# A change to a kernel

A Trainium2 kernel in Tile. Each change is traced through the code before it is run; then its result is given, and at the end why.

## The inputs

From the reference program:

~~~python
D_MODEL = 1024
BATCH = 1
SEQ = 512
DEPTH = 1
DEC_BATCH = 8
DEC_SEQ = 16
PAST_LEN = 128
CHUNK = 64
D_FF = 2816
N_HEADS = 16
N_KV_HEADS = 4
HEAD_DIM = 64
GROUP = N_HEADS // N_KV_HEADS
WINDOW = 128
WIN_CHUNKS = WINDOW // CHUNK
BAND = (WIN_CHUNKS + 1) * CHUNK
ATTN_Q = N_HEADS * HEAD_DIM
ATTN_KV = N_KV_HEADS * HEAD_DIM
SCALE = HEAD_DIM ** -0.5
HG_HEADS = 8
HG_DK = 128
HG_DV = D_MODEL // HG_HEADS
HG_FDIM = HG_HEADS * HG_DK
HG_IDIM = HG_HEADS * HG_DV
HG_BLOCK = 16
LOG_F_FLOOR = -60.0
LRU_WIDTH = D_MODEL
LRU_BLOCKS = 16
LRU_BW = LRU_WIDTH // LRU_BLOCKS
CONV_WIDTH = 4
LRU_C = 8.0
SPLIT_SIZES = (ATTN_Q, ATTN_KV, ATTN_KV, HG_FDIM, HG_FDIM, HG_IDIM, HG_IDIM, LRU_WIDTH, LRU_WIDTH, D_MODEL, D_MODEL, D_MODEL)
IN_COLS = ATTN_Q + 2 * ATTN_KV + 2 * HG_FDIM + 2 * HG_IDIM + 2 * LRU_WIDTH + 3 * D_MODEL
EPS = 1e-6
NEG = -1e30
kernel_name = "hybrid_streaming_swa_hgrn2_rglru_step"
_first_inputs = setup_inputs
_narrow_inputs = setup_inputs
~~~

The reference program's inputs, by name, type and shape:

~~~text
x_prompt: float32 [1, 512, 1024]
x_sample: float32 [8, 16, 1024]
cache_attn_k: float32 [1, 8, 128, 4, 64]
cache_attn_v: float32 [1, 8, 128, 4, 64]
state_hgrn: float32 [1, 8, 8, 128, 128]
state_conv: float32 [1, 8, 3, 1024]
state_lru: float32 [1, 8, 1024]
norm_ffn1: float32 [1, 1024]
w_ffn1_up: float32 [1, 1024, 5632]
w_ffn1_down: float32 [1, 2816, 1024]
norm_mix: float32 [1, 1024]
w_in: float32 [1, 1024, 10752]
q_norm: float32 [1, 64]
k_norm: float32 [1, 64]
attn_sinks: float32 [1, 16]
w_attn_o: float32 [1, 1024, 1024]
hgrn_lb_logits: float32 [1, 1024]
hgrn_o_norm: float32 [1, 128]
w_hgrn_o: float32 [1, 1024, 1024]
conv_w: float32 [1, 4, 1024]
conv_b: float32 [1, 1024]
lru_w_a: float32 [1, 16, 64, 64]
lru_b_a: float32 [1, 1024]
lru_w_x: float32 [1, 16, 64, 64]
lru_b_x: float32 [1, 1024]
lru_lambda: float32 [1, 1024]
w_lru_o: float32 [1, 1024, 1024]
w_out: float32 [1, 1024, 1024]
norm_ffn2: float32 [1, 1024]
w_ffn2_up: float32 [1, 1024, 5632]
w_ffn2_down: float32 [1, 2816, 1024]
~~~

## The kernel

This version passes the check below. Parts that the changes do not touch are left out, as marked.

~~~python
from contextlib import ExitStack
import concourse.bass as bass
import concourse.tile as tile
from concourse import mybir
from concourse._compat import with_exitstack
from concourse.masks import make_identity
F32 = mybir.dt.float32
F32R = mybir.dt.float32r
I32 = mybir.dt.int32
U8 = mybir.dt.uint8
AF = mybir.ActivationFunctionType
ALU = mybir.AluOpType
AX = mybir.AxisListType
P = 128
TP = 512
TS = 128
T = TP + TS
HT = T // 2
NT = T // P
D = 1024
KD = D // P
FF = 2816
NB = 8
SB = TS // NB
EPS = 1e-6
NEG = -1e30
AHEAD = (0, 1, 1, 1, 1, 2, 2, 4)
TABLES = {
# ... lines 29 to 35 left out
ANY_TABLE = (AF.Copy, AF.Identity, AF.Square)
class View:
    __slots__ = ("buf", "key", "steps", "proto")
    def __init__(self, buf, key=None, steps=(), proto=None):
        self.buf, self.key, self.steps = buf, key, steps
        self.proto = buf.proto() if proto is None else proto
    def _then(self, f):
        return View(self.buf, self.key, (*self.steps, f), f(self.proto))
    def __getitem__(self, ix):
        return self._then(lambda a: a[ix])
    def r(self, pattern, **sizes):
        return self._then(lambda a: a.rearrange(pattern, **sizes))
    def bc(self, axis, *shape):
        return self._then(lambda a: a.unsqueeze(axis).to_broadcast(list(shape)))
    def cast(self, dt):
        return self._then(lambda a: a.bitcast(dt))
    def at(self, key):
        return View(self.buf, key, self.steps, self.proto)
    @property
    def n(self):
        n = 1
        for s in self.proto.shape[1:]:
            n *= s
        return n
    @property
    def in_psum(self):
        return self.buf.psum
    def __call__(self):
        a = self.buf.ap
        for f in self.steps:
            a = f(a)
        return a
def ap_of(x):
    return x() if isinstance(x, View) else x
class Slot:
    __slots__ = ("ap", "lo", "hi", "free", "owner", "before", "region", "phase")
    def __init__(self, ap, lo=None, hi=None, region=None, phase=0):
        self.ap, self.lo, self.hi, self.free, self.owner, self.before = ap, lo, hi, 0.0, None, []
        self.region, self.phase = region, phase
    def place(self):
        return self.ap if self.region is None else self.region.tile(self.phase)[:, self.lo - self.region.base:self.hi - self.region.base]
class Region:
    def __init__(self, name, base, n, protos, make):
        self.name, self.base, self.n, self.protos, self.make = name, base, n, protos, make
        self.now, self.tiles = -1, {}
    def tile(self, phase):
        if phase not in self.tiles:
            assert phase > self.now
            self.now = phase
            self.tiles[phase] = self.make(self.name, self.n, phase)
        assert phase == self.now
        return self.tiles[phase]
    def slots(self, phase, at, n, k):
        return [Slot(self.protos[phase][:, a:a + n], self.base + a, self.base + a + n, self, phase)
                for a in range(at, at + n * k, n) if a + n <= self.n or 1 / 0]
class Tag:
    def __init__(self, name, slots, psum=False):
        self.name, self.slots, self.psum = name, slots, psum
        self.queue, self.next = [], 0
class Buf:
    __slots__ = ("tag", "ap", "lastw", "readers", "left", "end", "slot", "psum")
    def __init__(self, tag, ap=None):
        self.tag, self.ap, self.psum = tag, ap, tag is not None and tag.psum
        self.lastw, self.readers = {}, {}
        self.left, self.end, self.slot = 0, 0.0, None
    def proto(self):
        return self.ap if self.tag is None else self.tag.slots[0].ap
    @property
    def v(self):
        return View(self)
    def __getitem__(self, ix):
        return View(self)[ix]
class Op:
    __slots__ = ("alts", "prio", "npred", "succ", "ready", "news", "bufs", "func", "dma", "done", "mode")
class Sched:
    LAT = 0.15
    LAT_PE = 0.24
    LAT_TO_PE = 0.55
    LOAD = 1.35
    TO_R = 0.09
    RESIZE = 0.1
    def __init__(self):
        self.ops, self.tags = [], {}
        self.item, self.seq, self.late = 0, 0, 0.0
    def tag(self, name, slots, psum=False):
        for s in slots:
            for u in self.tags.values():
                v = [v for v in u.slots if s.lo is not None and v.lo is not None and (v.lo < s.hi and s.lo < v.hi or
                     s.region is not None and v.region is s.region and v.phase < s.phase)]
                if v:
                    s.before.append((u, v))
        self.tags[name] = Tag(name, slots, psum)
    def buf(self, tag):
        return Buf(self.tags[tag])
    def op(self, alts, reads=(), writes=(), func=None, dma=0, lag=None, mode=None):
        o = Op()
        o.mode = mode
        o.alts, o.func, o.dma, o.done = alts, func, dma, False
        self.seq += 1
        o.prio = (self.item + self.late) * 1e5 + self.seq if lag is None else (self.item - lag) * 1e5
        o.succ, o.npred, o.ready, o.news, o.bufs = [], 0, 0.0, [], []
        preds = {}
        rd = [(x.buf, x.key) for x in reads if isinstance(x, View)]
        wr = [(x.buf, x.key) for x in writes if isinstance(x, View)]
        def meets(a, b):
            return a is None or b is None or a == b
        for b, k in rd + wr:
            for kk, w in b.lastw.items():
                if meets(k, kk):
                    preds[id(w)] = w
        for b, k in wr:
            for kk, rs in b.readers.items():
                if meets(k, kk):
                    preds.update((id(x), x) for x in rs)
        for b, k in rd:
            b.readers.setdefault(k, []).append(o)
        for b, k in wr:
            if k is None:
                b.lastw, b.readers = {None: o}, {}
            else:
                b.lastw[k], b.readers[k] = o, []
        for b in {id(b): b for b, _ in rd + wr}.values():
            b.left += 1
            o.bufs.append(b)
            if b.tag is not None:
                o.news.append(b)
                if b.left == 1:
                    b.tag.queue.append(b)
        preds.pop(id(o), None)
        for x in preds.values():
            x.succ.append(o)
            o.npred += 1
        self.ops.append(o)
        return o
# ... lines 170 to 196 left out
    def stuck(self):
        o = next(o for o in self.ops if any(b.left for b in o.bufs) and o.npred == 0 and not o.done)
        why = [(b.tag.name, b.tag.next, [s.owner is not None for s in b.tag.slots],
                [(u.name, u.next, len(u.queue)) for s in b.tag.slots for u, _ in s.before if u.next < len(u.queue)])
               for b in o.news if b.slot is None]
        return f"operation {self.ops.index(o)} of {len(self.ops)}, item {o.prio / 1e5:.2f}: {why}"
# ... lines 203 to 206 left out
        loaded, dma_free, mode = "none", 0.0, (True, P)
        tables = dict(TABLES, none=())
        def enlist(o):
            for a in o.alts:
                ready[a[0]][id(o)] = o
# ... lines 212 to 214 left out
        for _ in range(len(self.ops)):
# ... lines 216 to 229 left out
                def key(c):
                    sw = e == "ACT" and c[1].func is not None and c[1].func not in tables[loaded]
                    if e == "PE" and c[1].mode[0] != mode:
                        return c[1].prio + 0.3 * 1e5
                    return c[1].prio + (0.35e5 if sw else 0.0)
# ... lines 235 to 277 left out
def trunk_kernel(ctx: ExitStack, tc: tile.TileContext, A: dict, O: list):
    nc = tc.nc
    S = Sched()
    pool = ctx.enter_context(tc.tile_pool(name="sb", bufs=1))
    psum = ctx.enter_context(tc.tile_pool(name="ps", bufs=1, space=bass.MemoryType.PSUM))
    def sb(name, shape, dt=F32):
        return pool.tile(shape, dt, tag=name, name=name)
    def dve(n, f, aps=0):
        return ("DVE", 0.066 + 1.042e-3 * n + 0.063 * aps, f)
    def act(n, f, aps=0, src=None):
        return ("ACT", 0.1 + 0.833e-3 * n + 0.093 * aps - (0.049 if src is not None and src.in_psum else 0.0), f)
    def pol(n, f):
        return ("POOL", 0.1 + n * 1e-3, f)
    def pick(alts, only):
        return [a for a in alts if only is None or a[0] in only]
    def tt(out, a, b, op, only=None):
        alts = [dve(out.n, lambda: nc.vector.tensor_tensor(out(), a(), b(), op=op))]
        return S.op(pick(alts, only), [a, b], [out])
    def ts(out, a, s1, op0, s2=None, op1=None, only=None):
        def on(eng):
            if op1 is None:
                eng.tensor_scalar(out(), a(), ap_of(s1), None, op0=op0)
            else:
                eng.tensor_scalar(out(), a(), ap_of(s1), ap_of(s2), op0=op0, op1=op1)
        alts = [dve(out.n * (1.0 if a.in_psum else 0.5), lambda: on(nc.vector), isinstance(s1, View) or isinstance(s2, View))]
        return S.op(pick(alts, only), [a, s1, s2], [out])
    def stt(out, a, s, b, op0, op1):
        return S.op([dve(out.n, lambda: nc.vector.scalar_tensor_tensor(out(), a(), ap_of(s), b(), op0=op0, op1=op1),
                         isinstance(s, View))], [a, s, b], [out])
    def fn(out, a, func, scale=1.0, bias=0.0, accum=None):
        aps = isinstance(scale, View) + isinstance(bias, View) + (accum is not None)
        kw = {}
        def f():
            if accum is not None:
                kw["accum_out"] = accum()
            nc.scalar.activation(out(), a(), func, bias=ap_of(bias), scale=ap_of(scale), **kw)
        return S.op([act(out.n, f, aps, a)], [a, scale, bias], [out] + ([accum] if accum is not None else []),
                    func=None if func in ANY_TABLE else func)
    def cp(out, a, only=None):
        alts = [act(out.n, lambda: nc.scalar.copy(out(), a()), 0, a),
                dve(out.n * (1.0 if a.in_psum else 0.5), lambda: nc.vector.tensor_copy(out(), a()))]
        if only is not None and "POOL" in only:
            alts.append(pol(out.n, lambda: nc.gpsimd.tensor_copy(out(), a())))
        return S.op(pick(alts, only), [a], [out])
    def recip(out, a):
        return S.op([dve(6.1 * out.n, lambda: nc.vector.reciprocal(out(), a()))], [a], [out])
    def fill(out, val, only=None):
        alts = [pol(out.n, lambda: nc.gpsimd.memset(out(), val)), dve(out.n, lambda: nc.vector.memset(out(), val))]
        return S.op(pick(alts, only), (), [out])
    def dma(out, a, lag=None, after=(), act=False):
        v = out if isinstance(out, View) else a
        alts = [("SP", 0.47, lambda: nc.sync.dma_start(ap_of(out), ap_of(a)))]
        if act:
            alts = [("ACT", 0.47, lambda: nc.scalar.dma_start(ap_of(out), ap_of(a)))]
        return S.op(alts, [a, *after], [out], dma=v.n * 4 * v.proto.shape[0], lag=lag)
    def mm(calls):
        def cost(o, l, m):
            if l.proto.dtype == F32R:
                return max(0.144, m.n * 0.4583e-3)
            w = o.proto.shape[0]
            if l.proto.shape[0] == 64 and w == P and m.n == 512:
                return 0.45
            return {32: 0.021 + 0.415e-3 * m.n, 64: max(0.112, 0.93e-3 * m.n)}.get(w, max(0.216, 0.011 + m.n / 600.0))
        dur = sum(cost(*c[:3]) for c in calls)
        def f():
            for o, l, m, s, e in calls:
                nc.tensor.matmul(o(), l(), m(), start=s, stop=e)
        modes = [(c[1].proto.dtype == F32R, c[0].proto.shape[0]) for c in (calls[0], calls[-1])]
        return S.op([("PE", dur, f)], [x for c in calls for x in c[1:3]], [c[0] for c in calls], mode=modes)
    def tr(calls):
        def f():
            for o, i, d in calls:
                nc.tensor.transpose(o(), i(), d())
        return S.op([("PE", sum(0.002 + 0.835e-3 * c[0].n for c in calls), f)], [x for c in calls for x in c[1:]], [c[0] for c in calls],
                    mode=[(False, P)] * 2)
    def fixed(name, shape, dt=F32):
        return Buf(None, sb(name, shape, dt))
    RA = fixed("RA", [P, 16, T], F32R)
    RB = fixed("RB", [P, 16, T], F32R)
    RS = fixed("RS", [P, T])
    ident = fixed("ident", [P, P])
    ones = fixed("ones", [P, P], F32R)
    bd64 = fixed("bd64", [P, P], F32R)
    ONEF = fixed("onef", [P, P])
    NPRM = 99
    PRM = fixed("PRM", [P, NPRM])
    DER = fixed("DER", [P, 32])
    EPSC = fixed("EPSC", [P, 1])
    HIST = fixed("HIST", [P, KD, 32])
    CB = fixed("CB", [P, KD, 36])
    SK = fixed("SK", [P, 32])
    NAR = 13864
    AR = sb("AR", [P, NAR])
    NH, NL = fixed("NH", [P, T], F32R), fixed("NL", [P, T], F32R)
    BH, BL = fixed("BH", [P, 2 * P], F32R), fixed("BL", [P, 2 * P], F32R)
    for name, n, dt in (("wr", 3, F32), ("wh", 2, F32R), ("wl", 2, F32R)):
        S.tag(name, [Slot(sb(f"{name}{i}", [P, KD, P], dt)) for i in range(n)])
    for name, n, w in (("pp", 4, 512), ("me", 2, 512), ("ml", 2, 512)):
        S.tag(name, [Slot(psum.tile([P, w], F32, tag=f"{name}{i}", name=f"{name}{i}")) for i in range(n)], True)
    def arena(at, tags, end=NAR):
        for name, n, k in tags:
            S.tag(name, [Slot(AR[:, at + i * n:at + (i + 1) * n], at + i * n, at + (i + 1) * n) for i in range(k)])
            at += n * k
        assert at <= end, (at, end)
    M0 = KD * T
    R_, F_ = RA.v.r("p k t -> p (k t)")(), AR
    types = {"RX": (F32, F32R, F32, F32R), "RY": (F32R, F32, F32R), "RW": (F32, F32R, F32, F32R)}
    def make(name, n, phase):
        return pool.tile([P, n], types[name][phase], tag=name, name=f"{name}{phase}")
    RX, RY, RW = (Region(name, base, n, [R_ if t is F32R else F_ for t in types[name]], make)
                  for name, base, n in (("RX", 100000, M0), ("RY", 200000, 4 * T), ("RW", 300000, 4096)))
    def in_region(region, phase, tags):
        at = 0
        for name, n, k in tags:
            S.tag(name, region.slots(phase, at, n, k))
            at += n * k
    def of_ar(at, n, k):
        assert at + n * k <= NAR
        return [Slot(AR[:, a:a + n], a, a + n) for a in range(at, at + n * k, n)]
    def combos_tags(sfx, ry, rx, at):
        S.tag("vx" + sfx, RW.slots(rx - 1, 0, T, 6) + of_ar(at, T, 4))
        S.tag("vB" + sfx, RX.slots(rx, 0, 2560, 2) + RY.slots(ry, 0, 2560, 1))
        arena(at, [("vS" + sfx, 512, 3), ("vr" + sfx, 1024, 1)])
        in_region(RW, rx, [("vh" + sfx, 512, 4), ("vl" + sfx, 512, 4)])
    F0 = M0 + T + 1024 + 6 * T
    in_region(RX, 0, [("x0", 1024, 4), ("xs", 1024, 1)])
    arena(0, [("X1", M0, 1), ("sq", T, 1), ("pst", 1024, 1), ("fA", T, 2), ("fB", T, 2), ("acc", T, 2)])
    combos_tags("", 0, 1, F0)
    arena(F0, [("nh", T, 3)])
    in_region(RX, 2, [("MG", M0, 1)])
    in_region(RY, 1, [("gx", T, 4)])
    in_region(RW, 2, [("qb", 1024, 2), ("pw", 1024, 2)])
    arena(0, [("ck", 512, 1), ("kc", 1024, 1), ("vc", 512, 2), ("vd", 1280, 1),
              ("kd", T, 4), ("pT", 1792, 1), ("sS", 512, 1), ("sT", 512, 1), ("sO", 256, 1), ("qs", 256, 2), ("ms", 512, 1),
              ("qq", T, 2), ("qt", T, 1), ("qr", T, 1), ("qu", T, 1), ("sm", 16, 4)])
    arena(0, [("lc", T, 3), ("lr", T, 3), ("li", T, 3), ("lt", T, 3), ("la", T, 3),
              ("lg", T, 3), ("bd", 256, 2), ("co", 1024, 1)])
    in_region(RW, 2, [("mgC", T, 6)])
    in_region(RY, 1, [("hA", T, 1), ("hvv", T, 1), ("hQ", T, 2)])
    arena(0, [("hS", T, 1), ("hK", T, 2), ("hV", T, 2), ("hG", T, 1),
              ("hT", T - 12, 2), ("hG2", T, 1), ("hatt", T, 2), ("hatc", 160, 2), ("hin", P, 2), ("hO", T, 1), ("hO2", T, 2), ("hKT", T, 1),
              ("hST", 512, 1), ("hS0", 1024, 2), ("hVb", 512, 1), ("msk", 128, 1)])
    in_region(RW, 2, [("mgB", T, 6)])
    A2 = M0 + 7 * T
    arena(0, [("X2", M0, 1)])
# ... lines 423 to 425 left out
    dram = ctx.enter_context(tc.tile_pool(name="dram", bufs=1, space=bass.MemoryType.DRAM))
    XD = Buf(None, dram.tile([KD, P, T], F32, tag="x_mid", name="x_mid"))
    S.op([("POOL", 0.6, lambda: make_identity(nc, ident.ap))], (), [ident.v])
    fill(ONEF.v, 1.0, only=("DVE",))
    cp(ones.v, ONEF.v, only=("DVE",))
    fill(EPSC.v, EPS, only=("DVE",))
    fill(ONEF[0:64, 64:128], 0.0, only=("DVE",))
    fill(ONEF[64:128, 0:64], 0.0, only=("DVE",))
    cp(bd64.v, ONEF.v, only=("DVE",))
    xp = A["x_prompt"][0].rearrange("(t p) d -> p t d", p=P)
    xs = A["x_sample"].rearrange("b t d -> (b t) d")
    X = S.buf("X1")
    SSQ = fixed("SSQ", [P, 3 * 32])
    ss, rst = SSQ[:, 0:20].r("p (t c) -> p t c", t=NT), SSQ[:, 32:37]
    def xk(m):
        return X.v.r("p (k t) -> p k t", k=KD)[:, m, :].at(m)
    def sv(bs, c):
        return bs[:, c * 256:(c + 1) * 256].at(c)
    def load_x():
        bs = S.buf("xs")
        xin = []
        for c in range(4):
# ... lines 448 to 450 left out
            if c == 0:
                load_params(("norm_ffn1",), 0, 8, lag=13, act=True)
            dma(v, xp[:, :, c * 256:(c + 1) * 256], lag=lag)
            dma(sv(bs, c), xs[:, c * 256:(c + 1) * 256], lag=lag)
            xin.append(v)
        xv = X.v.r("p (k t) -> p k t", k=KD)
        for c in range(4):
            pb = S.buf("ml")
            for h in range(2):
                pa, o = S.buf("me"), slice(h * P, (h + 1) * P)
                tr([(pa[:, t * P:(t + 1) * P], xin[c][:, t, o], ident.v) for t in range(4)])
                cp(xk(2 * c + h)[:, 0:TP], pa.v, only=("DVE", "ACT"))
            tr([(pb[:, h * P:(h + 1) * P], sv(bs, c)[:, h * P:(h + 1) * P], ident.v) for h in range(2)])
            for h in range(2):
                cp(xk(2 * c + h)[:, TP:T], pb[:, h * P:(h + 1) * P], only=("DVE", "ACT"))
                n1.split(2 * c + h, xk(2 * c + h))
        for c in range(4):
            tiles = [xin[c][:, t, :] for t in range(4)] + [sv(bs, c)]
            for t in range(NT):
                j = S.buf("sq")
                fn(j[:, 0:256], tiles[t], AF.Square, accum=ss[:, t, c:c + 1].at((t, c)))
    def first_rstd():
        v, u = SSQ[:, 40:45], SSQ[:, 48:53]
        one = ("DVE",)
# ... lines 475 to 477 left out
        tt(u, rst, rst, ALU.mult, only=one)
# ... lines 479 to 498 left out
        def place():
            ps = S.buf("ml")
            n = r1 - r0
            tr([(ps[:, :n], b[:n, :P], ident[:n, :n])])
            cp(PRM[:, r0:r1].at(r0), ps[:, :n], only=("DVE",))
# ... lines 504 to 506 left out
    G1, GM, G2, CVB, CVW, BA, BX, LAM, LBL, ON, QN, KN = 0, 8, 16, 24, 32, 64, 72, 80, 88, 96, 97, 98
    def prm(c, p0=0, p1=P):
        return PRM[p0:p1, c:c + 1].at(0 if c < 8 else 8)
    N8SP, P8SP, LBC, OML = 0, 8, 16, 24
    def der(c, k=0):
        return DER[:, c + k:c + k + 1]
# ... lines 513 to 516 left out
        one = ("DVE",)
        fn(z, lam, AF.Abs)
        fn(e, z, AF.Exp, scale=-1.0)
        ts(t, e, 2.0, ALU.add, only=one)
        recip(t, t)
        tt(t, e, t, ALU.mult, only=one)
        tt(t2, t, t, ALU.mult, only=one)
# ... lines 524 to 527 left out
        tt(s, s, t, ALU.mult, only=one)
# ... lines 529 to 533 left out
        tt(z, lb, lb, ALU.subtract, only=one)
        fn(e, z, AF.Exp)
        recip(t, e)
        tt(t, e, t, ALU.mult, only=one)
# ... lines 538 to 542 left out
        ps = S.buf("ml")
        tr([(ps[:, m * 32:m * 32 + 32], h[0:32, m * P:(m + 1) * P], ident[0:32, 0:32]) for m in range(KD)])
        cp(HIST.v.r("p m c -> p (m c)"), ps[:, 0:256], only=("DVE",))
    def hv(v):
        return v.r("p (a b) -> p a b", a=2)
    def halves(v, ps):
        return [(hv(v)[:, i, :], p[:, :HT]) for i, p in enumerate(ps)]
    class Norm:
        def __init__(self, row, R, sfx=""):
            self.row, self.R, self.sfx, self.acc = row, R, sfx, None
        def split(self, k, x):
            R, g = self.R, prm(self.row + k)
            fn(R[:, k, :].at(k), x, AF.Copy, scale=g)
            stt(R[:, 8 + k, :].at(8 + k), x, g, R[:, k, :].at(k).cast(F32), ALU.mult, ALU.subtract)
        def add(self, k):
            x = xk(k)
            self.split(k, x)
            s = S.buf(("sq" if self.acc else "acc") + self.sfx)
            fn(s[:, :T], x, AF.Square)
            if self.acc:
                n = S.buf("acc" + self.sfx)
                tt(n.v, self.acc.v, s[:, :T], ALU.add)
                s = n
            self.acc = s
# ... lines 567 to 584 left out
        pss = []
# ... lines 586 to 589 left out
        for i, ps in enumerate(pss):
# ... lines 591 to 595 left out
    def proj(w, r0, nk, c0, R):
        S.item += 1
        wr, wh, wl = S.buf("wr"), S.buf("wh"), S.buf("wl")
        r, h, l = (b[:, :nk, :] for b in (wr, wh, wl))
        dma(r, w[r0:r0 + nk * P, c0:c0 + P].rearrange("(k p) f -> p k f", p=P), lag=4)
        S.op([act(nk * P, lambda: nc.scalar.copy(h(), r())), dve(nk * P * 0.5, lambda: nc.vector.tensor_copy(h(), r()))], [r], [h], lag=2)
        S.op([dve(nk * P, lambda: nc.vector.tensor_tensor(l(), r(), h().bitcast(F32), op=ALU.subtract))], [r, h], [l], lag=1.5)
        ps = [S.buf("pp") for _ in range(2)]
        for k in range(nk):
            mm([(ps[i][:, :HT], a[:, k, :], R[:, o + k, i * HT:(i + 1) * HT].at(o + k), k == 0 and j == 0, k == nk - 1 and j == 2)
                for j, (a, o) in enumerate(((wh, 0), (wh, 8), (wl, 0))) for i in range(2)])
        return ps
    def scaled(tag, ps, late=False):
        b = S.buf(tag)
        for i, (o, p) in enumerate(halves(b.v, ps)):
            if late:
                cp(o, p, only=("ACT", "DVE"))
            else:
                tt(o, p, hv(RS.v)[:, i, :], ALU.mult)
        if late:
            tt(b.v, b.v, RS.v, ALU.mult)
        return b
    def parts(R, k, v):
        cp(R[:, k, :].at(k), v, only=("ACT",))
        tt(R[:, 8 + k, :].at(8 + k), v, R[:, k, :].at(k).cast(F32), ALU.subtract)
    CHUNKS, ASIDE, LATE = ((0, 4), (4, 6), (10, 6), (16, 6)), 0, 4.0
# ... lines 622 to 628 left out
        def x(h, n, q):
            return vs[(h * 2 + q) * 2 + n]
        def put(dst, q, v):
            hi, lo = dst(0, q), dst(1, q)
            cp(hi, v, only=("ACT",))
            tt(lo, v, hi.cast(F32), ALU.subtract)
        def in_r(j):
            return lambda part, q: R[:, 4 * j + 2 * part + q, :].at(4 * j + 2 * part + q)
        def in_b(b):
            return lambda part, q: b[:, (2 * part + q) * T:(2 * part + q + 1) * T].at((part, q))
# ... lines 639 to 649 left out
        def rest():
            for q in range(2):
                put(ops["x11"], q, x(0, 0, q))
            for name, h, n in (("x21", 1, 0), ("x22", 1, 1)):
                for q in range(2):
                    put(ops[name], q, x(h, n, q))
            for q in range(2):
                tt(x(0, 1, q), x(0, 1, q), x(0, 0, q), ALU.subtract)
                put(ops["t1"], q, x(0, 1, q))
        return ops, rest
    def pair(wu, f, ops, sfx):
        S.item += 2
        gr, ur = S.buf("wr"), S.buf("vr" + sfx)
        U = ur.v.r("p (k f) -> p k f", k=KD)
        for v, c0 in ((gr.v, f * P), (U, FF + f * P)):
            dma(v, wu[:, c0:c0 + P].rearrange("(k p) f -> p k f", p=P), lag=6)
        def sub(out, a, b, lag, op=ALU.subtract):
            S.op([dve(out.n, lambda: nc.vector.tensor_tensor(out(), a(), b(), op=op))], [a, b], [out], lag=lag)
        def hi(out, a, lag):
            S.op([act(out.n, lambda: nc.scalar.copy(out(), a()))], [a], [out], lag=lag)
        def half(b):
            return b.v.r("p (k f) -> p k f", k=4)
# ... lines 672 to 676 left out
        def parts_of(name, v, lag):
            h, l = S.buf("vh" + sfx), S.buf("vl" + sfx)
            H, L = half(h), half(l)
            hi(H, v, lag)
            sub(L, v, H.cast(F32), lag - 0.1)
            G[name] = H, L
# ... lines 683 to 692 left out
        def product(w, x):
            (H, L), B, ps = G[w], ops[x], S.buf("pp")
            def of(part, k):
                return B(part, k // 2).r("p (a b) -> p a b", a=2)[:, k % 2, :]
            for q in range(2):
                mm([(ps[:, :HT], a[:, k, :], of(part, k), k == 0 and j == 0, k == 3 and j == 2)
                    for k in (2 * q, 2 * q + 1) for j, (a, part) in enumerate(((H, 0), (H, 1), (L, 0)))])
            return ps[:, :HT]
# ... lines 701 to 708 left out
        ps = product("s1", "t1")
# ... lines 710 to 714 left out
    def ffn(wu, wd, norm, R, H, sfx, done, aside=()):
        ops = None
        for f0, nf in CHUNKS:
            for f in range(nf):
# ... lines 719 to 723 left out
                else:
                    late = not sfx and f < 2
                    g = scaled("fA" + sfx, proj(wu, 0, KD, f * P, R), late)
                    fn(g.v, g.v, AF.Silu)
# ... lines 728 to 736 left out
            for m in range(KD):
                ps = proj(wd, f0 * P, nf, m * P, H)
                for o, p in halves(xk(m), ps):
                    stt(o, p, 0.5, o, ALU.mult, ALU.add)
                if f0 + nf == 22:
                    done(m)
# ... lines 743 to 746 left out
    def spill(m):
        nm.add(m)
        dma(XD[m].at(m), xk(m))
    place = []
    def more_params():
        place.append(load_params(("norm_mix", "norm_ffn2", "conv_b", "conv_w", "lru_b_a", "lru_b_x", "lru_lambda",
                                  "hgrn_lb_logits", "hgrn_o_norm", "q_norm", "k_norm"), 8, NPRM))
    ffn(A["w_ffn1_up"][0], A["w_ffn1_down"][0], G1, RA, RB, "", spill, ((4, more_params), (8, lambda: place[0]())))
    lru_params()
    nm.rstd()
    W = A["w_in"][0]
    (AQ, AK, AV, HQ, HF, HI, HG, LX, LG, GA, GB, GC) = (0, 1024, 1280, 1536, 2560, 3584, 4608, 5632, 6656, 7680, 8704, 9728)
    MG = S.buf("MG")
    def mg(m):
        return MG.v.r("p (k t) -> p k t", k=KD)[:, m, :].at(m)
    def gate(col, m, tag=None):
        g = mg(m) if tag is None else S.buf(tag).v
        for i, (o, p) in enumerate(halves(g, proj(W, 0, KD, col + m * P, RA))):
            tt(o, p, hv(RS.v)[:, i, :], ALU.mult)
        fn(g, g, AF.Sigmoid)
        return g
    def merge(wo, gates, more=None):
        for m in range(KD):
            ps = proj(wo, 0, KD, m * P, RB)
            g = mg(m) if gates is None else gates[m]
            for o, p in halves(g, ps):
                tt(o, p, o, ALU.mult)
            if gates is not None:
                tt(mg(m), mg(m), g, ALU.add)
                if len(gates) < KD:
                    gates.append(more(len(gates)))
    early, pre = [], []
    def branch(m):
        return scaled("gx", proj(W, 0, KD, LX + m * P, RA))
    def attention():
        ck, cv = A["cache_attn_k"][0], A["cache_attn_v"][0]
        sk = A["attn_sinks"][0].rearrange("(m two) -> two m", two=2)
        for h in range(2):
            dma(SK[h * 64:h * 64 + 64, 0:8].at(h), sk[h:h + 1, :].to_broadcast([64, 8]), after=(PRM.v,))
            for b in range(4):
                p0 = b * 32 + h * 16
                dma(SK[p0:p0 + 16, 8:16].at((b, h)), sk[h:h + 1, :].to_broadcast([16, 8]), after=(PRM.v,))
        ts(SK[:, 16:32], SK[:, 0:16], -1.0, ALU.mult, only=("DVE",))
        ms = S.buf("ms")
        mi = S.buf("qt")
        i1, i2 = mi[:, 0:256].cast(I32), mi[:, 256:512].cast(I32)
        v1, v2 = i1.r("p (g t) -> p g t", g=2), i2.r("p (g t) -> p g t", g=2)
        S.op([("POOL", 0.5, lambda: nc.gpsimd.iota(v1(), [[0, 2], [0, P]], base=0, channel_multiplier=1))], (), [v1.at(0)])
        S.op([("POOL", 0.5, lambda: nc.gpsimd.iota(v2(), [[-64, 2], [1, P]], base=0, channel_multiplier=0))], (), [v2.at(1)])
        ts(v1.at(0), v1.at(0), 5, ALU.arith_shift_right, only=("DVE",))
        ts(v2.at(1), v2.at(1), 4, ALU.arith_shift_right, only=("DVE",))
        mv = ms.v.r("p (g c) -> p g c", g=2)
        fill(mv[:, :, 0:P], 0.0)
        tt(mv[:, :, P:], v1.at(0), v2.at(1), ALU.not_equal, only=("DVE",))
        ts(mv[:, :, P:], mv[:, :, P:], NEG, ALU.mult, only=("DVE",))
        qbs, qss, pws = ([S.buf(t) for _ in range(2)] for t in ("qb", "qs", "pw"))
        for b in qbs + qss + pws:
            fill(b.v, 0.0, only=("POOL",))
        def qknorm(ps):
            q, s, r, u = scaled("qq", ps), S.buf("qt"), S.buf("qr"), S.buf("qu")
            rnorm(q, s, r, u, bd64, 64)
            return q, r
        kd = [S.buf("kd") for _ in range(4)]
        ko = S.buf("sT")
        for j in range(2):
            q, r = qknorm(proj(W, 0, KD, AK + j * P, RA))
            for h in range(2):
                a, b = h * 64, h * 64 + 64
                o = 64 - a
                k = kd[2 * j + h]
                stt(k[a:b, :].at(h), q[a:b, :], prm(KN, a, b), r[a:b, :], ALU.mult, ALU.mult)
                dma(k[o:o + 64, :].at(1 - h), k[a:b, :].at(h))
                ps = S.buf("ml")
# ... lines 820 to 825 left out
        V = vd.v.r("p (t g d) -> p t g d", t=NT, g=4)
        for j in range(2):
            q = scaled("qq", proj(W, 0, KD, AV + j * P, RA))
            for t0, t1 in ((0, 4), (4, 5)):
                ps = S.buf("me")
                tr([(ps[:, (t - t0) * P:(t - t0 + 1) * P], q[:, t * P:(t + 1) * P], ident.v) for t in range(t0, t1)])
                cp(V[:, t0:t1, 2 * j:2 * j + 2, :].at((j, t0)), ps[:, :(t1 - t0) * P].r("p (t g d) -> p t g d", t=t1 - t0, g=2), only=("ACT", "DVE"))
# ... lines 833 to 835 left out
        def load_cache(g):
            kc, vc = S.buf("kc"), S.buf("vc")
            dma(vc.v.r("p (b d) -> p b d", b=NB), cv[:, :, g, :].rearrange("b r d -> r b d"))
            for h in range(2):
                c, ps = S.buf("ck"), S.buf("ml")
                for two in range(2):
                    dma(c.v.r("p (b two d) -> p b two d", b=4, two=2)[:, :, two, :].at(two), ck[4 * h:4 * h + 4, :, g, :].rearrange("b r d -> r b d"))
                tr([(ps[:, i * P:(i + 1) * P], c[:, i * P:(i + 1) * P], ident.v) for i in range(4)])
                cp(kc[:, h * 512:(h + 1) * 512].at(h), ps.v, only=("ACT",))
            cache[g] = kc, vc
        def prompt(m, g, qb):
            pT = S.buf("pT")
            for hh in range(2):
                sm = S.buf("sm")
                mx, den, es = sm[:, 0:4], sm[:, 4:8], sm[:, 8:12]
                pw3 = pws[hh].v.r("p (c k) -> p c k", c=4)
                win = {}
                for i in range(2):
                    ps = S.buf("me")
                    calls = []
                    for c in (2 * i, 2 * i + 1):
                        n = hh * 4 + c
                        w = min(n + 1, 3) * 64
                        o = (c % 2) * 192
                        e = 192 if c % 2 == 0 else 256
                        win[c] = ps[:, o:o + w], pw3[:, c, e - w:e].at(c)
                        calls.append((win[c][0], qb[:, n * P:(n + 1) * P], kd[g][:, (n + 1) * 64 - w:(n + 1) * 64], True, True))
                    mm(calls)
                    if hh == 0 and i == 0:
                        red = [(mx[:, c:c + 1].at(i), win[c][0]) for c in range(2)]
                    else:
                        red = [(mx[:, 2 * i:2 * i + 2].at(i), ps[:, 0:384].r("p (c k) -> p c k", c=2))]
                    for a, b in red:
                        S.op([dve(b.n, lambda a=a, b=b: nc.vector.tensor_reduce(a(), b(), AX.X, ALU.max))], [b], [a])
                    mi, di, ei = (x[:, 2 * i:2 * i + 2].at(i) for x in (mx, den, es))
                    ts(mi, mi, -0.125, ALU.mult, SK[:, 16 + m:17 + m], ALU.min, only=("DVE",))
                    fn(ei, mi, AF.Exp, bias=SK[:, m:m + 1])
                    for c in (2 * i, 2 * i + 1):
                        fn(win[c][1], win[c][0], AF.Exp, scale=0.125, bias=mx[:, c:c + 1].at(i), accum=den[:, c:c + 1].at(i))
                    tt(di, di, ei, ALU.add, only=("DVE",))
                    recip(di, di)
                    for c in (2 * i, 2 * i + 1):
                        ts(win[c][1], win[c][1], den[:, c:c + 1].at(i), ALU.mult)
                for i in range(2):
                    w0 = 1 if hh == 0 and i == 0 else 0
                    pt, t = S.buf("ml"), hh * 2 + i
                    tr([(pt[:, (w * 2 + e) * P:(w * 2 + e + 1) * P], pw3[:, 2 * i + e, w * P:(w + 1) * P].at(2 * i + e), ident.v)
                        for w in range(w0, 2) for e in range(2)])
                    cp(pT[:, t * 512 - 256 * (1 - w0):t * 512 + 256].at(t), pt[:, w0 * 256:], only=("ACT", "DVE"))
            po = S.buf("ml")
            def pv_of(k, n):
                src = pT[:, k * 512:k * 512 + n * 256].r("p (c h q) -> p c h q", h=2, q=64)
                mm([(po[h * 64:h * 64 + 64, k * P:(k + n) * P].r("p (c q) -> p c q", q=64), V[:, k, g, :], src[:, :, h, :], k == 0, k == 3)
                    for h in range(2)])
            for k, n in ((0, 2), (2, 2), (1, 2), (3, 1)):
                pv_of(k, n)
            hi, lo = (RB[:, o + m, 0:TP].at(o + m) for o in (0, 8))
            cp(hi, po.v, only=("ACT",))
            tt(lo, po.v, hi.cast(F32), ALU.subtract)
        def sample(m, g, qs):
            kc, vc = cache[g]
            ps = S.buf("me")
            calls = []
            for gg in range(2):
                for b in range(4):
                    calls.append((ps[b * 32:b * 32 + 32, gg * 256:gg * 256 + P], qs[:, gg * P + b * 32:gg * P + b * 32 + 32],
                                  kc[:, (gg * 4 + b) * P:(gg * 4 + b + 1) * P], True, True))
            for gg in range(2):
                calls.append((ps[:, gg * 256 + P:gg * 256 + 256], qs[:, gg * P:(gg + 1) * P], kd[g][:, TP:T], True, True))
            mm(calls)
            s = S.buf("sS")
            sm = S.buf("sm")
            mx, den, es = sm[:, 0:2], sm[:, 4:6], sm[:, 8:10]
            sv = s.v.r("p (g k) -> p g k", g=2)
            tt(s.v, ps.v, ms.v, ALU.add)
            S.op([dve(512, lambda: nc.vector.tensor_reduce(mx(), sv(), AX.X, ALU.max))], [sv], [mx])
            ts(mx, mx, -0.125, ALU.mult, SK[:, 24 + m:25 + m], ALU.min, only=("DVE",))
            fn(es, mx, AF.Exp, bias=SK[:, 8 + m:9 + m])
            for gg in range(2):
                fn(sv[:, gg, :], sv[:, gg, :], AF.Exp, scale=0.125, bias=mx[:, gg:gg + 1], accum=den[:, gg:gg + 1])
            tt(den, den, es, ALU.add, only=("DVE",))
            recip(den, den)
            pt, st = S.buf("ml"), S.buf("sT")
            tr([(pt[:, (w * 2 + gg) * P:(w * 2 + gg + 1) * P], sv[:, gg, w * P:(w + 1) * P], ident.v) for w in range(2) for gg in range(2)])
            cp(st.v, pt.v, only=("ACT", "DVE"))
            po, so, pf = S.buf("ml"), S.buf("sO"), S.buf("ml")
            for gg in range(2):
                c = slice(gg * 64, gg * 64 + 64)
                calls = [(po[:, c], st[:, 256 + gg * P:256 + (gg + 1) * P], V[:, 4, g, :], True, False)]
                for b in range(4):
                    n = gg * 4 + b
                    calls.append((po[b * 32:b * 32 + 32, c], st[:, n * 32:n * 32 + 32], vc[:, n * 64:n * 64 + 64], False, True))
                mm(calls)
            for gg in range(2):
                ts(so[:, gg * P:(gg + 1) * P].r("p (two d) -> p two d", two=2), po[:, gg * 64:gg * 64 + 64].bc(1, P, 2, 64), den[:, gg:gg + 1], ALU.mult)
            tr([(pf[:, gg * P:(gg + 1) * P], so[:, gg * P:(gg + 1) * P], ident.v) for gg in range(2)])
            for h in range(2):
                a, b = h * 64, h * 64 + 64
                src = pf[a:b, 0:256].r("p (b h q) -> p b h q", b=NB, h=2)[:, :, h, :]
                hi, lo = (RB[a:b, o + m, TP:T].at(o + m).r("p (b q) -> p b q", b=NB) for o in (0, 8))
                cp(hi, src, only=("ACT",))
                tt(lo, src, hi.cast(F32), ALU.subtract)
        def query(m):
            q, r = qknorm(proj(W, 0, KD, AQ + m * P, RA))
            qb, qs = qbs[m % 2], qss[m % 2]
            for h in range(2):
                a, b = h * 64, h * 64 + 64
                stt(qb[a:b, :].at(h).r("p (n h q) -> p n h q", n=8, h=2)[:, :, h, :], q[a:b, 0:TP].r("p (n q) -> p n q", n=8), prm(QN, a, b),
                    r[a:b, 0:TP].r("p (n q) -> p n q", n=8), ALU.mult, ALU.mult)
                stt(qs[a:b, :].at(h).r("p (b h q) -> p b h q", b=NB, h=2)[:, :, h, :], q[a:b, TP:T].r("p (b q) -> p b q", b=NB), prm(QN, a, b),
                    r[a:b, TP:T].r("p (b q) -> p b q", b=NB), ALU.mult, ALU.mult)
        query(0)
        load_cache(0)
        gates = iter(range(KD))
        for m in range(KD):
            if m + 1 < KD:
                query(m + 1)
            prompt(m, m // 2, qbs[m % 2])
            sample(m, m // 2, qss[m % 2])
            if m in (1, 3, 5):
                load_cache((m + 1) // 2)
            for _ in range(AHEAD[m]):
                if (n := next(gates, None)) is not None:
                    gate(GA, n)
                else:
                    early.append(branch(len(early)))
        merge(A["w_attn_o"][0], None)
    def smp(v):
        return v[:, TP:T].r("p (b t) -> p b t", b=NB)
    def lru():
        bds = [S.buf("bd") for _ in range(2)]
        for b in bds:
            fill(b.v, 0.0)
        for j in range(4):
            xcs, rs, igs, las, lts = [], [], [], [], []
            for i in range(2):
# ... lines 972 to 978 left out
                xc = S.buf("lc")
                fn(xc.v, y.v, AF.Identity, scale=prm(CVW + 24 + m), bias=prm(CVB + m))
                for t in range(3):
                    s = 3 - t
                    w = prm(CVW + t * 8 + m)
                    stt(xc[:, s:TP], y[:, 0:TP - s], w, xc[:, s:TP], ALU.mult, ALU.add)
                    stt(smp(xc.v)[:, :, s:], smp(y.v)[:, :, :SB - s], w, smp(xc.v)[:, :, s:], ALU.mult, ALU.add)
                    hist = HIST[:, m, 0:24].r("p (b j) -> p b j", b=NB)[:, :, t:]
                    stt(smp(xc.v)[:, :, :s], hist, w, smp(xc.v)[:, :, :s], ALU.mult, ALU.add)
                cp(CB[:, m, 0:3].at(m), y[:, TP - 3:TP], only=("POOL", "DVE"))
                cp(CB[:, m, 3:27].at(m).r("p (b j) -> p b j", b=NB), smp(y.v)[:, :, SB - 3:], only=("POOL", "DVE"))
                r, ig = S.buf("lr"), S.buf("li")
                for h, l, x in ((BH.v, BL.v, bd.v), (NH.v, NL.v, xc.v)):
                    cp(h, x, only=("ACT",))
                    tt(l, x, h.cast(F32), ALU.subtract)
                for w, o, bias in ((0, r, BA), (1, ig, BX)):
                    for q in range(2):
                        ps = S.buf("me")
                        mm([(ps[:, :HT], a[:, w * P:(w + 1) * P], hv(b.v)[:, q, :], a is BH and b is NH, a is BL)
                            for a, b in ((BH, NH), (BH, NL), (BL, NH))])
                        fn(hv(o.v)[:, q, :], ps[:, :HT], AF.Sigmoid, bias=prm(bias + m))
                tt(ig.v, ig.v, xc.v, ALU.mult)
                rs.append(r), igs.append(ig)
            hss = []
            for i in range(2):
# ... lines 1004 to 1042 left out
        more = lambda m: gate(GC, m, "mgC")
# ... lines 1044 to 1046 left out
    def heads(i):
        return [scaled(t, proj(W, 0, KD, c + i * P, RA)) for t, c in (("hA", HF), ("hQ", HQ), ("hvv", HI))]
    def hgrn():
        mk = S.buf("msk")
        M1, BM, PM = mk[:, 0:32], mk[:, 112:116], mk[:, 120:122]
        LV = mk[:, 32:112].cast(U8)
# ... lines 1053 to 1055 left out
        one = ("DVE",)
# ... lines 1057 to 1061 left out
        ts(im, im, 31, ALU.bitwise_and, only=one)
        tt(x, im, il, ALU.bitwise_xor, only=one)
        ts(f0, x, 0.0, ALU.is_equal, only=one)
        ts(f1, x, 1.0, ALU.is_equal, only=one)
        tt(f2, il, im, ALU.is_gt, only=one)
        tt(f1, f1, f2, ALU.mult, only=one)
        tt(M1, f0, f1, ALU.add, only=one)
# ... lines 1069 to 1082 left out
        def flip(out, v):
            for t0, t1 in ((0, 4), (4, 5)):
                ps = S.buf("me")
                tr([(ps[:, (t - t0) * P:(t - t0 + 1) * P], v[:, t * P:(t + 1) * P], ident.v) for t in range(t0, t1)])
                cp(out[:, t0 * P:t1 * P].at(t0), ps[:, :(t1 - t0) * P], only=("ACT",))
        def blocks(v, h):
            return v.r("p (n two h) -> p n two h", two=2, h=h)
        def head(i):
            hf, Q, vv = pre.pop()
            K = S.buf("hK")
            fn(K.v, hf.v, AF.Sigmoid, scale=-1.0)
            fn(hf.v, hf.v, AF.Sigmoid)
            F = hf
# ... lines 1096 to 1157 left out
            KT = S.buf("hKT")
            flip(KT, K)
            ST = S.buf("hST")
# ... lines 1161 to 1201 left out
        more = lambda m: gate(GB, m, "mgB")
# ... lines 1203 to 1213 left out
    X = S.buf("X2")
# ... lines 1215 to 1218 left out
        ps = proj(A["w_out"][0], 0, KD, m * P, RA)
# ... lines 1220 to 1225 left out
    def finish(m):
        y = S.buf("yo")
        for t0, t1 in ((0, 4), (4, 5)):
            ps = S.buf("me")
            tr([(ps[:, (t - t0) * P:(t - t0 + 1) * P], xk(m)[:, t * P:(t + 1) * P], ident.v) for t in range(t0, t1)])
            cp(y[:, t0 * P:t1 * P].at(t0), ps[:, :(t1 - t0) * P])
        dma(yp[:, :, m * P:(m + 1) * P], y[:, 0:TP].r("p (t d) -> p t d", t=4))
        dma(O[1][:, m * P:(m + 1) * P], y[:, TP:T])
# ... lines 1234 to 1236 left out
_INS = ["x_prompt", "x_sample", "cache_attn_k", "cache_attn_v", "state_hgrn", "state_conv", "state_lru",
# ... lines 1238 to 1240 left out
_OUTS = [(512, 1024), (128, 1024), (128, 256), (128, 256), (8, 128, 128), (3, 1024), (1, 1024),
         (128, 256), (128, 256), (8, 8, 128, 128), (24, 1024), (8, 1024)]
_SHAPES = [(1, 512, 1024), (8, 16, 1024), (1, 1, 128, 4, 64), (1, 1, 128, 4, 64), (1, 1, 8, 128, 128), (1, 1, 3, 1024),
           (1, 1, 1024), (1, 8, 16, 4, 64), (1, 8, 16, 4, 64), (1, 8, 8, 128, 128), (1, 8, 3, 1024), (1, 8, 1024)]
def kernel(**inputs):
# ... lines 1246 to 1252 left out
    for name in _INS:
        a = _np.ascontiguousarray(inputs[name])
        arrays[f"in_{name}_dram"] = a
        args[name] = nc.dram_tensor(f"in_{name}_dram", a.shape, _mybir.dt.from_np(a.dtype), kind="ExternalInput").ap()
    for i, shape in enumerate(_OUTS):
        outs.append(nc.dram_tensor(f"out_{i}_dram", shape, _mybir.dt.float32, kind="ExternalOutput").ap())
# ... lines 1259 to 1263 left out
~~~

## The check

Each version is built for the chip and then run in the instruction-level simulator with its race detector on. The run must end, and the outputs must be finite and agree with the reference within bounds. A version can fail by a data race, a semaphore race, a deadlock, NaN or inf, wrong values, a read of memory that it has not written, or a refusal by the build. The simulator fills memory that was never written with NaN and refuses most reads of bytes that still belong to an earlier tile. Tile gives a tile its slot at its first write; tiles of one tag take their slots in the order in which the code first writes them, while other ready work may be reordered; a deadlock over slots is found when the kernel is built. The race detector takes semaphore waits and drains, with what follows from them, as order. Queue order serves between TensorE's matmuls and transposes, except in the row-tile case below; on another engine it does not order a compute instruction's write after an earlier compute instruction's read, whatever the distance. It also counts as data races, when nothing orders them, two engines on one PSUM bank and 32-partition quadrant, reads included; two matmuls from different row tiles of one tiling mode into one bank and quadrant; and two Pool instructions in which different Q7 cores both read or both write the same 16 partitions, the cores being counted from each operand's start partition. A wait on an engine's compute instruction covers its earlier compute instructions. Most reads of SBUF or PSUM bytes last written under another tensor's name are refused, padding included.

## Change 1, to the kernel above

~~~diff
--- before.py
+++ after.py
@@ -335,6 +335,8 @@
             if l.proto.dtype == F32R:
                 return max(0.144, m.n * 0.4583e-3)
             w = o.proto.shape[0]
+            if l.proto.shape[0] == 64 and w == 64:
+                return max(0.054, 0.42e-3 * m.n)
             if l.proto.shape[0] == 64 and w == P and m.n == 512:
                 return 0.45
             return {32: 0.021 + 0.415e-3 * m.n, 64: max(0.112, 0.93e-3 * m.n)}.get(w, max(0.216, 0.011 + m.n / 600.0))
@@ -365,8 +367,8 @@
     EPSC = fixed("EPSC", [P, 1])
     HIST = fixed("HIST", [P, KD, 32])
     CB = fixed("CB", [P, KD, 36])
-    SK = fixed("SK", [P, 32])
-    NAR = 13864
+    SK = fixed("SK", [P, 48])
+    NAR = 13824
     AR = sb("AR", [P, NAR])
     NH, NL = fixed("NH", [P, T], F32R), fixed("NL", [P, T], F32R)
     BH, BL = fixed("BH", [P, 2 * P], F32R), fixed("BL", [P, 2 * P], F32R)
@@ -406,7 +408,7 @@
     arena(F0, [("nh", T, 3)])
     in_region(RX, 2, [("MG", M0, 1)])
     in_region(RY, 1, [("gx", T, 4)])
-    in_region(RW, 2, [("qb", 1024, 2), ("pw", 1024, 2)])
+    in_region(RW, 2, [("qb", 512, 2), ("pw", 1024, 2)])
     arena(0, [("ck", 512, 1), ("kc", 1024, 1), ("vc", 512, 2), ("vd", 1280, 1),
               ("kd", T, 4), ("pT", 1792, 1), ("sS", 512, 1), ("sT", 512, 1), ("sO", 256, 1), ("qs", 256, 2), ("ms", 512, 1),
               ("qq", T, 2), ("qt", T, 1), ("qr", T, 1), ("qu", T, 1), ("sm", 16, 4)])
@@ -782,11 +784,14 @@
         ck, cv = A["cache_attn_k"][0], A["cache_attn_v"][0]
         sk = A["attn_sinks"][0].rearrange("(m two) -> two m", two=2)
         for h in range(2):
-            dma(SK[h * 64:h * 64 + 64, 0:8].at(h), sk[h:h + 1, :].to_broadcast([64, 8]), after=(PRM.v,))
+            for e in range(2):
+                a = (h ^ e) * 64
+                dma(SK[a:a + 64, 0:16].r("p (m e) -> p m e", e=2)[:, :, e].at((h, e, 0)), sk[h:h + 1, :].to_broadcast([64, 8]), after=(PRM.v,))
             for b in range(4):
                 p0 = b * 32 + h * 16
-                dma(SK[p0:p0 + 16, 8:16].at((b, h)), sk[h:h + 1, :].to_broadcast([16, 8]), after=(PRM.v,))
+                dma(SK[p0:p0 + 16, 32:40].at((b, h)), sk[h:h + 1, :].to_broadcast([16, 8]), after=(PRM.v,))
         ts(SK[:, 16:32], SK[:, 0:16], -1.0, ALU.mult, only=("DVE",))
+        ts(SK[:, 40:48], SK[:, 32:40], -1.0, ALU.mult, only=("DVE",))
         ms = S.buf("ms")
         mi = S.buf("qt")
         i1, i2 = mi[:, 0:256].cast(I32), mi[:, 256:512].cast(I32)
@@ -800,7 +805,7 @@
         tt(mv[:, :, P:], v1.at(0), v2.at(1), ALU.not_equal, only=("DVE",))
         ts(mv[:, :, P:], mv[:, :, P:], NEG, ALU.mult, only=("DVE",))
         qbs, qss, pws = ([S.buf(t) for _ in range(2)] for t in ("qb", "qs", "pw"))
-        for b in qbs + qss + pws:
+        for b in qss + pws:
             fill(b.v, 0.0, only=("POOL",))
         def qknorm(ps):
             q, s, r, u = scaled("qq", ps), S.buf("qt"), S.buf("qr"), S.buf("qu")
@@ -859,7 +864,11 @@
                         o = (c % 2) * 192
                         e = 192 if c % 2 == 0 else 256
                         win[c] = ps[:, o:o + w], pw3[:, c, e - w:e].at(c)
-                        calls.append((win[c][0], qb[:, n * P:(n + 1) * P], kd[g][:, (n + 1) * 64 - w:(n + 1) * 64], True, True))
+                        for o in range(2):
+                            h = o ^ (c % 2)
+                            a = slice(h * 64, h * 64 + 64)
+                            calls.append((win[c][0][o * 64:o * 64 + 64, :], qb[a, n * 64:(n + 1) * 64], kd[g][a, (n + 1) * 64 - w:(n + 1) * 64],
+                                          True, True))
                     mm(calls)
                     if hh == 0 and i == 0:
                         red = [(mx[:, c:c + 1].at(i), win[c][0]) for c in range(2)]
@@ -868,8 +877,9 @@
                     for a, b in red:
                         S.op([dve(b.n, lambda a=a, b=b: nc.vector.tensor_reduce(a(), b(), AX.X, ALU.max))], [b], [a])
                     mi, di, ei = (x[:, 2 * i:2 * i + 2].at(i) for x in (mx, den, es))
-                    ts(mi, mi, -0.125, ALU.mult, SK[:, 16 + m:17 + m], ALU.min, only=("DVE",))
-                    fn(ei, mi, AF.Exp, bias=SK[:, m:m + 1])
+                    stt(mi, mi, -0.125, SK[:, 16 + 2 * m:18 + 2 * m], ALU.mult, ALU.min)
+                    tt(ei, mi, SK[:, 2 * m:2 * m + 2], ALU.add)
+                    fn(ei, ei, AF.Exp)
                     for c in (2 * i, 2 * i + 1):
                         fn(win[c][1], win[c][0], AF.Exp, scale=0.125, bias=mx[:, c:c + 1].at(i), accum=den[:, c:c + 1].at(i))
                     tt(di, di, ei, ALU.add, only=("DVE",))
@@ -884,9 +894,9 @@
                     cp(pT[:, t * 512 - 256 * (1 - w0):t * 512 + 256].at(t), pt[:, w0 * 256:], only=("ACT", "DVE"))
             po = S.buf("ml")
             def pv_of(k, n):
-                src = pT[:, k * 512:k * 512 + n * 256].r("p (c h q) -> p c h q", h=2, q=64)
-                mm([(po[h * 64:h * 64 + 64, k * P:(k + n) * P].r("p (c q) -> p c q", q=64), V[:, k, g, :], src[:, :, h, :], k == 0, k == 3)
-                    for h in range(2)])
+                src = pT[:, k * 512:k * 512 + n * 256].r("p (t x q) -> p t x q", x=4, q=64)
+                mm([(po[h * 64:h * 64 + 64, k * P:(k + n) * P].r("p (t e q) -> p t e q", e=2, q=64), V[:, k, g, :],
+                     src[:, :, 1:3, :] if h else src[:, :, 0:4:3, :], k == 0, k == 3) for h in range(2)])
             for k, n in ((0, 2), (2, 2), (1, 2), (3, 1)):
                 pv_of(k, n)
             hi, lo = (RB[:, o + m, 0:TP].at(o + m) for o in (0, 8))
@@ -909,8 +919,8 @@
             sv = s.v.r("p (g k) -> p g k", g=2)
             tt(s.v, ps.v, ms.v, ALU.add)
             S.op([dve(512, lambda: nc.vector.tensor_reduce(mx(), sv(), AX.X, ALU.max))], [sv], [mx])
-            ts(mx, mx, -0.125, ALU.mult, SK[:, 24 + m:25 + m], ALU.min, only=("DVE",))
-            fn(es, mx, AF.Exp, bias=SK[:, 8 + m:9 + m])
+            ts(mx, mx, -0.125, ALU.mult, SK[:, 40 + m:41 + m], ALU.min, only=("DVE",))
+            fn(es, mx, AF.Exp, bias=SK[:, 32 + m:33 + m])
             for gg in range(2):
                 fn(sv[:, gg, :], sv[:, gg, :], AF.Exp, scale=0.125, bias=mx[:, gg:gg + 1], accum=den[:, gg:gg + 1])
             tt(den, den, es, ALU.add, only=("DVE",))
@@ -938,10 +948,9 @@
         def query(m):
             q, r = qknorm(proj(W, 0, KD, AQ + m * P, RA))
             qb, qs = qbs[m % 2], qss[m % 2]
+            stt(qb.v, q[:, 0:TP], prm(QN), r[:, 0:TP], ALU.mult, ALU.mult)
             for h in range(2):
                 a, b = h * 64, h * 64 + 64
-                stt(qb[a:b, :].at(h).r("p (n h q) -> p n h q", n=8, h=2)[:, :, h, :], q[a:b, 0:TP].r("p (n q) -> p n q", n=8), prm(QN, a, b),
-                    r[a:b, 0:TP].r("p (n q) -> p n q", n=8), ALU.mult, ALU.mult)
                 stt(qs[a:b, :].at(h).r("p (b h q) -> p b h q", b=NB, h=2)[:, :, h, :], q[a:b, TP:T].r("p (b q) -> p b q", b=NB), prm(QN, a, b),
                     r[a:b, TP:T].r("p (b q) -> p b q", b=NB), ALU.mult, ALU.mult)
         query(0)
~~~

### Trace

1. The hunks in order.
- `cost`: a new estimate for matmuls with 64 contraction rows and 64 output partitions. It alters only the schedule chosen by `Sched`.
- `SK` grows from `[P, 32]` to `[P, 48]`; `NAR` falls from 13864 to 13824.
- Tag `qb` in `RW` phase 2 shrinks from 1024 to 512 columns per slot; `pw` moves from offset 2048 to 1024.
- Sink DMAs: prompt sinks go to `SK[:, 0:16]` interleaved by `e`, sample sinks to `SK[:, 32:40]`, negatives to 16:32 and 40:48.
- The zero fill of `qbs` is removed.
- Score matmul in `prompt`: one 128-row matmul per window becomes two 64-row, 64-column matmuls into the same `me` tile.
- Softmax statistics: `stt`, `tt`, `fn` with two-column sinks.
- `pv_of`: new views of `pT` and `po` (tag `ml`).
- `sample`: `SK` columns 40+m and 32+m.
- `query`: one `stt` writes all of `qb`.

2. Does the arena still fit? `SK` adds 16·4 = 64 bytes per partition and `AR` loses 40·4 = 160, so the total shrinks by 96 bytes. `F0` = 5120+640+1024+3840 = 10624. In `combos_tags`, `of_ar(10624, 640, 4)` ends at 13184 and `arena` ends at 10624+1536+1024 = 13184. The attention arena sums 512+1024+1024+1280+2560+1792+512+512+256+512+512+1280+640·3+64 = 13760, under 13824. The lru arena is 18·640+512+1024 = 13056. The hgrn arena: 640+1280+1280+640 = 3840; +1256 = 5096; +640+1280+320+256 = 7592; +640+1280+640 = 10152; +512+2048+512+128 = 13352. All printed ones fit. Lines 423 to 425 hold the second FFN's arenas and are left out; no guess is made about them.

3. Is `SK` written before it is read? The pairs (h,e) give: (0,0) partitions 0:64, even columns; (0,1) partitions 64:128, odd; (1,0) partitions 64:128, even; (1,1) partitions 0:64, odd. Columns 0:16 are covered on all 128 partitions. The sample DMAs with p0 = b·32+h·16 cover 0..127 of columns 32:40. Both `ts` lines read views with key `None`, which meets every DMA key, so they follow all the writes. Column 2m+e on partition half o holds the sink of head h = o^e.

4. Is `qb` fully written without the fill? `stt(qb.v, q[:, 0:TP], prm(QN), r[:, 0:TP], ...)` writes 128 × 512, the whole slot. Head 0 sits on partitions 0:64 and head 1 on 64:128. All SBUF inputs start at partition 0. The old code read `prm(QN, 64, 128)` for h = 1, so that column holds both halves. The removed Pool fills take away their own edges. `pw` slots end at 1024+2048 = 3072 ≤ 4096.

5. Score matmuls by hand. The inner `for o in range(2)` reuses `o`, but `win[c]` is already sliced and `o` is reassigned on the next `c`, so the name does no harm. For m = 0, hh = 0, i = 0 there is one `ps = S.buf("me")`, a `[P, 512]` fp32 tile, which is one 2 KiB bank.
- c = 0, n = 0, w = 64, columns 0:64. o = 0: h = 0, operands on SBUF partitions 0:64, output partitions 0:64. o = 1: h = 1, operands 64:128, output 64:128.
- c = 1, n = 1, w = 128, columns 192:320. o = 0: h = 0^1 = 1, operands 64:128, output 0:64. o = 1: h = 0, operands 0:64, output 64:128.
- Middle trip hh = 0, i = 1: c = 2 writes columns 0:192, c = 3 columns 192:384, the same pairing. The last trip hh = 1, i = 1 (n = 6, 7) repeats it.

6. Which tiles are these? The Trainium skill, "TensorE: Matmul & The Clock Gate", states that the row position follows the start partition of the operands and the column position follows the start partition of the output. The four calls in one `mm(calls)` therefore sit at (row 0, col 0), (row 64, col 64), (row 64, col 0), (row 0, col 64), all of size 64×64, one tiling mode. Output partitions 0:64 (quadrants 0 and 1) of the bank are written by call 1 from row tile 0 and by call 3 from row tile 64. Partitions 64:128 are written by call 2 from row tile 64 and call 4 from row tile 0.

7. Does anything order call 1 before call 3? `f()` in `mm` issues `nc.tensor.matmul` back to back, with no wait or drain written. Every `Sched` dependency lies between ops, and the four calls are one op. The column ranges 0:64 and 192:320 are disjoint, and no other engine touches `ps` between them. Tile gives two TensorE instructions into one bank queue order only, and the check accepts that order except across row tiles of one tiling mode in one quadrant. The Trainium skill, "PSUM — Partial Sum Buffer", states that different row tiles cannot access one bank at the same time, that software must synchronise them, and that two such writes into one bank and quadrant raise the collision error. Disjoint columns do not lift it. The old single matmul used all 128 rows and had no such pair. The suspicion holds, and it lies inside one op, so it is present on every schedule, from the first `prompt(0, 0, ...)`.

8. Values of the scores. `kd[g]` carries the key on both halves through `dma(k[o:o + 64, :].at(1 - h), k[a:b, :].at(h))`. Every call has start and stop set and overwrites its own columns; clearing bits leaves the data. For window c, half o holds head o^(c%2). `mi` columns are c = 2i, 2i+1, parity e = 0, 1, which matches `SK[:, 16 + 2m:18 + 2m]` from step 3. For m = 7 the slice is 30:32, in range. `ei = exp(mi + sink)` equals the old biased form; the order `stt`, `tt` on VectorE, then `fn`, follows key `i`.

9. `pv_of`. Each 256-column group of `pT` is x = 2e + partition half. Head 0 is (e=0, o=0) → x = 0 and (e=1, o=1) → x = 3, which is `0:4:3`. Head 1 is x = 1 (e=0) and x = 2 (e=1), which is `1:3`, both in order of e. For (k, n) = (0, 2) the output is 256 columns as t=2, e=2, q=64; for (3, 1) the source is 1536:1792, inside the slot. These matmuls use 128 rows and differ only in column tile. The flags are unchanged. The moving operand now has three free dimensions; no printed line refuses it, and this remains a small build risk.

10. `sample` reads columns 40+m and 32+m, at most 47 and 39, all written in step 3.

11. Weighing. Space, coverage, sinks and `pv_of` indices close. The unseen arena lines and the strided views leave a possible refusal, not a shown one. The certain fault is steps 6 and 7: matmuls from row tiles 0 and 64 into the same bank and quadrants with queue order only. The forecast is a data race on the `me` bank at the first score matmuls.

Verdict before the run: it fails with a data race (chance of passing: 7 in 100).

### Result

The version failed with a data race.

~~~text
PsumBankConflict: PSUM bank conflict (core 0): PE WRITE(me0_90) and the earlier PE WRITE(me0_90) both use PSUM bank 4, partitions 0-31, and nothing orders them: the earlier instruction is PE instruction #3396 and engine PE is only synchronized with PE instructions through #3387. PSUM collision: two Tensor Engine matmuls from different row tiles (stationary operands at SBUF partitions 0 and 64, tiling mode 64x64) write the same PSUM bank quadrant (partitions 0-63 and 0-63) without ordering. The PE array runs different row tiles of one tiling mode concurrently; on trn2 this is NRT error 1004 (PSUM_COLLISION) at 4 or more fp32 columns per matmul and silently wrong sums at 1-2 columns.
Prior Instruction I-4645 :  PE Matmult wait:S[Activation_49]>=312 out=[dt.float32@me0_90_set:[[512, 64], [1, 64]]] in=[dt.float32@AR_74_set+5760:[[13824, 64], [1, 64]], dt.float32@RW2_3769_set:[[4096, 64], [1, 64]]] start_tensor_calc=True stop_tensor_calc=True tile_size=(64, 64) tile_position=(0, 0) 
Current Instruction I-4647 :  PE Matmult out=[dt.float32@me0_90_set+192:[[512, 64], [1, 128]]] in=[dt.float32@AR_74_set+890496:[[13824, 64], [1, 128]], dt.float32@RW2_3769_set+262208:[[4096, 64], [1, 64]]] start_tensor_calc=True stop_tensor_calc=True tile_size=(64, 64) tile_position=(64, 0) 
~~~

## Trying a fix

Steps 6 and 7 found this fault. I-4645 at `tile_position=(0, 0)` is call 1 and I-4647 at (64, 0), offset 192, is call 3, both in `me0_90`, bank 4, partitions 0-63; PE is synchronized only through #3387, before #3396. The even and odd window need separate banks.

~~~diff
--- before.py
+++ after.py
@@ -857,12 +857,11 @@
                 win = {}
                 for i in range(2):
-                    ps = S.buf("me")
-                    calls = []
                     for c in (2 * i, 2 * i + 1):
+                        ps = S.buf("me")
+                        calls = []
                         n = hh * 4 + c
                         w = min(n + 1, 3) * 64
-                        o = (c % 2) * 192
                         e = 192 if c % 2 == 0 else 256
-                        win[c] = ps[:, o:o + w], pw3[:, c, e - w:e].at(c)
+                        win[c] = ps[:, 0:w], pw3[:, c, e - w:e].at(c)
                         for o in range(2):
                             h = o ^ (c % 2)
@@ -870,9 +869,6 @@
                             calls.append((win[c][0][o * 64:o * 64 + 64, :], qb[a, n * 64:(n + 1) * 64], kd[g][a, (n + 1) * 64 - w:(n + 1) * 64],
                                           True, True))
-                    mm(calls)
-                    if hh == 0 and i == 0:
-                        red = [(mx[:, c:c + 1].at(i), win[c][0]) for c in range(2)]
-                    else:
-                        red = [(mx[:, 2 * i:2 * i + 2].at(i), ps[:, 0:384].r("p (c k) -> p c k", c=2))]
+                        mm(calls)
+                    red = [(mx[:, c:c + 1].at(i), win[c][0]) for c in (2 * i, 2 * i + 1)]
                     for a, b in red:
                         S.op([dve(b.n, lambda a=a, b=b: nc.vector.tensor_reduce(a(), b(), AX.X, ALU.max))], [b], [a])
~~~

Each `me` tile now gets row tile 0 on one half of its partitions and row tile 64 on the other, so no quadrant sees both. A reused bank waits for the reduction and exponential that read it. Two windows hold both `me` slots at once, but slots are queued in code order and no earlier user needs a later one. The failed version reached the simulator, so the build risks of the trace shrink; wrong values further on remain possible. Chance of passing: 88 in 100.

The patched version passed the check.

The run confirms that the even and odd windows in separate `me` tiles remove the conflict and that the values of the change agree; the patched version was not run on a chip. The patch cures the fault. The text before the run says that the windows "need separate banks", which is too strict: by the check's rule, `h = o` with matching sinks and `pv_of` views would also keep each quadrant to one row tile, in one bank; that form was not run. The patch gives up the two-window reduction and a free `me` slot for the next pair's scores.

## Why change 1 failed

The rule comes from the message and agrees with the Trainium skill, "PSUM — Partial Sum Buffer": different row tiles of one tiling mode must not write one bank and quadrant unsynchronised. The original single 128-row matmul had no second row tile.

In the repair the two row tiles still share a bank in different quadrants, and the page words its ban by bank; that case on a chip is not run. The failing version would be at fault on a chip too: for such a pair the page measures error 1004 from 4 fp32 columns per matmul upward.

The trace in hindsight. Steps 5 to 7 decided it, and they hold. The race message shows that the build accepted the version, which settles the doubt in step 2 over the left-out arenas and the build risk in step 9 over the strided `pv_of` views. Step 2 flagged the left-out lines; step 8 relies on `kd[g]`, which is computed from what `qknorm` returns, and `rnorm`, which `qknorm` calls, is left out. The failing run stopped before its outputs were compared; the patched version keeps the sinks of step 8 and the views of step 9, and its outputs agreed with the reference.

To carry over. When a 128-row matmul is split into 64-row matmuls, list for each call the operand start partition, the PSUM tile and the output quadrants, and check that no bank and quadrant is written from two row tiles of one tiling mode with queue order alone. Disjoint columns in the bank do not separate them.
